# A change to a kernel

A Trainium2 kernel in raw Bass. Each change is traced through the code before it is run; then its result is given, and at the end why.

## The inputs

From the reference program:

~~~python
D_MODEL = 1024
BATCH = 1
SEQ = 256
DEPTH = 2
NSA_HEADS = 8
NSA_GROUPS = 2
NSA_HPG = NSA_HEADS // NSA_GROUPS
NSA_DK = 64
NSA_DV = 64
CMP_BLOCK = 32
CMP_STRIDE = 16
SLC_BLOCK = 64
N_SELECT = 16
WINDOW = 512
MLA_HEADS = 8
MLA_NOPE = 64
MLA_ROPE = 32
MLA_V = 64
MLA_Q_RANK = 384
MLA_KV_RANK = 256
ROPE_THETA = 10000.0
D_FF = 2816
N_MOD = 9
Q_BLOCK = 128
NORM_EPS = 1e-6
IN_SPLITS = (
    NSA_HEADS * NSA_DK,
    NSA_GROUPS * NSA_DK,
    NSA_GROUPS * NSA_DV,
    NSA_GROUPS * NSA_DK,
    NSA_GROUPS * NSA_DV,
    NSA_GROUPS * NSA_DK,
    NSA_GROUPS * NSA_DV,
    3 * NSA_HEADS,
    MLA_Q_RANK,
    MLA_KV_RANK,
    MLA_ROPE,
    2 * D_MODEL,
)
IN_TOTAL = sum(IN_SPLITS)
DEPTH_2 = 1
CONV_WIDTH = 512
CONV_K = 3
N_HEADS = 8
HEAD_DIM = 64
ATTN_WIDTH = N_HEADS * HEAD_DIM
N_GROUPS = 4
EXPERTS_PER_GROUP = 8
N_EXPERTS = N_GROUPS * EXPERTS_PER_GROUP
TOP_K_IN_GROUP = 2
D_EXPERT = 256
EPS = 1e-6
_drawn_inputs = setup_inputs
def setup_inputs(seed=0):
    out = dict(first_inputs(seed))
    for name, value in second_inputs(seed + 1).items():
        if name != "x":
            out[name + "_2"] = value
    return out
def setup_inputs(seed=0):
    import zlib
    import numpy as np
    out = dict(_drawn_inputs(seed))
    spreads = {}
    factors = {'cmpk_pe': 4.185,
     'mla_q_norm': 8.0,
     'mla_kv_norm': 8.0,
     'norm1_w_2': 5.949,
     'b_forget_2': 35.576,
     'q_norm_w_2': 56.18,
     'k_norm_w_2': 54.486,
     'norm2_w_2': 26.826,
     'b_router_group_2': 39.31,
     'b_router_expert_2': 52.04}
    for name, (base, spread) in spreads.items():
        noise = np.random.default_rng([zlib.crc32(name.encode()), seed]).standard_normal(out[name].shape)
        drawn = base * np.exp(spread * noise) if base else spread * noise
        out[name] = __import__('jax').numpy.asarray(drawn.astype(out[name].dtype))
    for name, factor in factors.items():
        out[name] = (out[name] * factor).astype(out[name].dtype)
    return out
~~~

## The kernel

This version passes the check below. Parts that the changes do not touch are left out, as marked.

~~~python
import numpy as np
from contextlib import ExitStack
import concourse.bass as bass
from concourse import mybir
F32 = mybir.dt.float32
F32R = mybir.dt.float32r
BF16 = mybir.dt.bfloat16
ALU = mybir.AluOpType
ACT = mybir.ActivationFunctionType
AX = mybir.AxisListType
P = 128
S = 256
T = S // P
D = 1024
KD = D // P
DEPTH = 2
HEADS = 8
DH = 64
# ... lines 19 to 24 left out
PER_GROUP = EXPERTS // EXPERT_GROUPS
CMP_BLOCK, CMP_STRIDE = 32, 16
# ... lines 27 to 31 left out
BLK = 2048
UNIT = 3 * BLK
# ... lines 34 to 38 left out
HALVES, HALF_BLK = 2, BLK // 2
MOE_F0 = DEPTH * 2 * FFN_UNITS
TILE_GROUPS = EXPERT_GROUPS + 1
IN_LINE, LAST_BEHIND = (0, 1, 2), (-1, 0, 4)
LAST_UNIT = (-1, 0, 3)
PAIRS = 3 * KD // 2
STAGES = 3 * DEPTH + 2
# ... lines 46 to 51 left out
K_ID, K_ONE, K_DIST, K_MASK, K_CMPB, K_COS, K_SIN, K_VALID, K_TRI, K_TIE8, K_TIE4, K_PLACE, K_BASE = np.cumsum(
    [0, 128, 128, 384, 384, 256, 64, 64, 2, 256, 64, 16, 128]).tolist()
K_ALL = K_BASE + EXPERT_GROUPS
V_BADA, V_GAIN, V_N2, V_CONV, V_QN, V_KN, V_BF, V_BR = np.cumsum(
    [0, STAGES * 24, 8 * DEPTH, 8, 12, 1, 1, 8]).tolist()
V_ALL = V_BR + 1
# ... lines 58 to 61 left out
def program(nc, stream, experts, ada, c_rows, consts, vecs, layer_vecs, cmp_w1, fnorm, x_in, out):
    ctx = ExitStack()
    with ctx:
        def sb(name, shape, dt=F32):
            return ctx.enter_context(nc.sbuf_tensor(name, shape, dt))
        def sem(name):
            return ctx.enter_context(nc.semaphore(name))
        raw = sb("raw", [P, UNIT])
        w_hi = sb("w_hi", [P, UNIT], F32R)
        w_lo = sb("w_lo", [P, UNIT], F32R)
        x = sb("x", [P, T, D])
        uT_hi = sb("uT_hi", [P, KD, S], F32R)
        uT_lo = sb("uT_lo", [P, KD, S], F32R)
        gate_bc = sb("gate_bc", [P, D])
        ada_w = sb("ada_w", [P, 2, 2, D])
        mods = sb("mods", [P, 56])
        mods_step, mods_gate = sb("mods_step", [P, 4]), sb("mods_gate", [P, 8])
        cst = sb("cst", [P, K_ALL])
        vec = sb("vec", [P, V_ALL])
        lvec = sb("lvec", [P, L_ALL])
        modf = sb("modf", [P, 24])
        stat = sb("stat", [P, 112])
# ... lines 84 to 106 left out
        def halves(j, place):
            return [(slice(j * BLK + i * HALF_BLK, j * BLK + (i + 1) * HALF_BLK), place[..., i * HALF_BLK:(i + 1) * HALF_BLK])
                    for i in range(HALVES)]
# ... lines 110 to 128 left out
        xn, uTf, diag = at(0, T, D), at(2048, KD, S), at(4096, KD, P)
        diag_mix, diag_hyb = at(5120, KD, P), at(3072, KD, P)
        first_w = [at(5120, 2, D), at(5120 + BLK, 2, D), ada_w[:, 0], ada_w[:, 1], at(5120 + 2 * BLK, 2, D)]
        c_bc, c_next = cmpw[:, 1, 1024:2048], cmpw[:, 0, 1024:2048]
# ... lines 133 to 199 left out
        ACC, GU, HT, SPARE = bank[0:4], bank[4:6], bank[6], bank[7]
        YT = [(bank[4], bank[5]), (bank[6], bank[3])]
        SPREAD = [bank[2], bank[3], bank[5], bank[7]]
        landed = [sem(f"block_landed{r}") for r in range(3)]
        hi_done, split_done = sem("blocks_hi"), sem("blocks_split")
        used = [sem(f"block_used{j}") for j in range(3)]
        far_landed = [sem(f"far_block_landed{r}") for r in range(3)]
        x_landed, cst_landed, vec_landed, fn_landed = sem("x_landed"), sem("cst_landed"), sem("vec_landed"), sem("fn_landed")
        lvec_landed, out_landed = sem("lvec_landed"), sem("out_landed")
        ada_landed = [sem("ada_landed0"), sem("ada_landed1")]
        first_landed = [sem(f"first_landed{i}") for i in range(5)]
        c_landed, c_ready, ada_done, mods_kept, mod_ready = sem("c_landed"), sem("c_ready"), sem("ada_done"), sem("mods_kept"), sem("mod_ready")
        x_ready, ss_done, ms_done, sq_done = sem("x_ready"), sem("ss_done"), sem("ms_done"), sem("sq_done")
        rstd_done, xn_done = sem("rstd_done"), sem("xn_done")
        diag_done, gate_psum, gate_ready = sem("diag_done"), sem("gate_psum"), sem("gate_ready")
        uT_psum, uTf_done_a, uTf_done_v = sem("uT_psum"), sem("uTf_done_a"), sem("uTf_done_v")
        uT_hi_done, uT_ready = sem("uT_hi_done"), sem("uT_ready")
        gu0_done, silu_done, h_done = sem("gu0_done"), sem("silu_done"), sem("h_done")
# ... lines 218 to 244 left out
        xn_hi_done, xn_ready, ys_hi_done = sem("xn_hi_done"), sem("xn_ready"), sem("ys_hi_done")
        sel_ready, count_psum, further_ready, pick_ready = sem("sel_ready"), sem("count_psum"), sem("further_ready"), sem("pick_ready")
        ew_ready, pick_T_psum, pick_T_ready = sem("ew_ready"), sem("pick_T_psum"), sem("pick_T_ready")
        sw_psum = sem("sparse_w_psum")
# ... lines 249 to 255 stand in the diff
        JOBS = NSA_JOBS + MLA_JOBS
        HYB_JOBS = [(3, qt, g) for qt in (1, 0) for g in (0, 1)]
        NJ = len(JOBS)
        K_BANKS = (5, 6, 4, 5)
        GATE_CHUNKS = [[(j // 3, k) for k in ((0, 1, 2), (3, 4, 5), (6, 7))[j % 3]] for j in range(NJ)]
        JOB_SPLITS = {0: (4, 0), 2: (4, 1), 3: (4, 2), 5: (5, 0), 6: (5, 1), 8: (5, 2), 9: (6, 0), 11: (6, 1)}
        def gate_place(i, k):
            at_ = 3 * UNIT + BLK + (i * KD + k) * 512
            return at_ // UNIT, at_ % UNIT
        GATHER_BANKS = (0, 1, 2, 3, 7, 5, 6, 4)
# ... lines 266 to 271 stand in the diff
            if part == "gate1":
                return (1, b + (i // 2 + 1), g0 + i) if i % 2 == 0 else (0, a + (i // 2 + 1), g0 + i)
            if part == "ffn1":
                return [(1, b + (i + 2), g0 + (i * 2 + 2)), (0, a + (i + 2), g0 + (i * 2 + 3))]
# ... lines 276 to 281 left out
        def late_pair(i):
            return (1, 22 * DEPTH + i // 2 + 1, FIRST_PAIRS + LAYER_PAIRS * DEPTH + i) if i % 2 == 0 else (
                0, 14 * DEPTH + i // 2 + 1, FIRST_PAIRS + LAYER_PAIRS * DEPTH + i)
        def expert_place(half, odd, j, order):
# ... lines 286 to 289 left out
            return raw[:, (r - 3) * BLK:(r - 2) * BLK], landed[r - 3], (MOE_U0 + turn_) * 16 + 16
        def after(half, odd):
            return (half, 1) if not odd else (half + 1, 0)
        def f32(ap):
            return ap.bitcast(F32)
        block = ctx.enter_context(nc.Block())
        @block.sync
        def _(sp):
# ... lines 298 to 315 stand in the diff
                        sp.wait_ge(split_done, (i * 3 + r - 2) * HALVES)
                        sp.dma_start(raw[:, r * BLK:(r + 1) * BLK], stream[i * 3 + r]).then_inc(landed[r], 16)
            def load(half, odd, i, j, at_, order=LAST_BEHIND, again=True):
                if again:
                    sp.wait_ge(split_done, ((MOE_U0 + half * 2 + odd) * 3 + order[j] - 5) * HALVES)
                place, sem_, _ = expert_place(half, odd, j, order)
                sp.dma_start(place, experts[at_ + (i * 3 + j)]).then_inc(sem_, 16)
            def load_first(half, at_, again):
                load(half, 0, 0, 0, at_, IN_LINE, again)
                load(half, 0, 0, 1, at_, IN_LINE, again)
                load(half, 1, 1, 0, at_, again=again)
            def load_rest(half, n, at_):
                with sp.Fori(0, n // 2 - 1) as i:
# ... lines 329 to 338 left out
            sp.wait_ge(ada_done, STAGES * PAIRS)
            sp.wait_ge(uc_psum, 2)
            sp.wait_ge(qkn_ms, 1)
# ... lines 342 to 344 left out
            sp.wait_ge(further_ready, 1)
            first_block = sp.value_load(further[0:1, 0:1], min_val=0, max_val=3 * (EXPERTS - PER_GROUP))
            with sp.If(sp.value_load(further[0:1, 1:2], min_val=0, max_val=1) > 0):
                load_first(EXPERTS // 2, first_block, True)
                load_rest(EXPERTS // 2, PER_GROUP, first_block)
                sp.wait_ge(x_ready, 2 * (3 * DEPTH + 5))
            sp.wait_ge(x_ready, 2 * (3 * DEPTH + 4))
            sp.dma_start(out.rearrange("(t p) d -> p t d", p=P), x[:, :, :]).then_inc(out_landed, 16)
            sp.wait_ge(out_landed, 16)
        @block.gpsimd
        def _(pool):
            def load(place, before):
                slot, _, g = place
                pool.wait_ge(ada_done, g - before)
                pool.dma_start(ada_w[:, slot], ada[g]).then_inc(ada_landed[slot], 16)
# ... lines 360 to 374 left out
        def _(act):
            def split(u, js, order=IN_LINE):
                for j in js:
                    r = (order[j] + 3) % 3
                    act.wait_ge(landed[r], (u + (order[j] - r) // 3) * 16 + 16)
                    act.wait_ge(used[j], u + 1)
                    for b, v in halves(j, raw[:, r * BLK:(r + 1) * BLK]):
                        act.activation(w_hi[:, b], v, ACT.Copy).then_inc(hi_done, 1)
            def expert_split(half, odd, js, order=LAST_BEHIND):
                for j in js:
                    place, sem_, count = expert_place(half, odd, j, order)
                    act.wait_ge(sem_, count)
                    act.wait_ge(used[j], half * 2 + (MOE_U0 + odd + 1))
                    for b, v in halves(j, place):
                        act.activation(w_hi[:, b], v, ACT.Copy).then_inc(hi_done, 1)
            def sqrt_ahead(i):
                act.activation(stat[:, 33 + i:34 + i], ones[:, 0:1], ACT.Sqrt)
            def rms_squares(q, late=None):
                for t in range(T):
                    act.wait_ge(x_ready, 2 * q + t + 1)
                    act.activation(xn[:, t], x[:, t], ACT.Square, accum_out=ss[:, t:t + 1]).then_inc(ss_done, 1)
                    act.wait_ge(ms_done, 2 * q + t + 1)
                    act.activation(sq[:, t:t + 1], ms[:, t:t + 1], ACT.Sqrt).then_inc(sq_done, 1)
                    if late is not None:
                        split(late, (t,))
            def norm(q, n, late=None, c_row=None):
                rms_squares(q, late)
                if c_row is not None:
                    act.dma_start(c_bc, c_rows[0]).then_inc(c_landed, 16)
                    act.dma_start(c_next, c_rows[c_row]).then_inc(c_landed, 16)
                act.wait_ge(mod_ready, n + 1)
                for b in range(4):
                    if b % 2 == 0:
                        act.wait_ge(uT_psum, 4 * n + b + 2)
                        for k in (2 * b + 2, 2 * b + 3):
# ... lines 410 to 418 stand in the diff
                    act.activation(c_bc, c_bc, ACT.Silu).then_inc(c_ready, 1)
                    act.activation(c_next, c_next, ACT.Silu).then_inc(c_ready, 1)
            def gate_out(n, h, b):
                act.wait_ge(gate_psum, 2 * n + h + 1)
                act.activation(gate_bc[:, h * 512:(h + 1) * 512], b[:, :], ACT.Copy).then_inc(gate_ready, 1)
            def silu(u, f):
                act.wait_ge(gu0_done, f + 1)
                act.activation(act_g[:, 0], GU[0][:, 0:F_UNIT], ACT.Silu).then_inc(silu_done, 1)
                act.wait_ge(used[1], u + 2)
                act.activation(act_g[:, 1], GU[1][:, 0:F_UNIT], ACT.Silu).then_inc(silu_done, 1)
            def h_split(f):
                act.wait_ge(hT_psum, f + 1)
                act.activation(hT_hi[:, :, :], HT[:, :].rearrange("p (f s) -> p f s", f=2), ACT.Copy).then_inc(hT_hi_done, 1)
            def ffn(u0, f0, n, stage):
                split(u0 + 1, (0,), LAST_BEHIND)
                silu(u0, f0)
# ... lines 435 to 451 left out
            def merge(u0, m):
                split(u0, (2,))
                split(u0 + 1, (0, 1))
                for t in range(T):
                    for b in range(2):
                        act.wait_ge(yT_psum, 4 * m + 2 * t + b + 1)
                        act.activation(yT_hi[:, 4 * b:4 * b + 4, t * P:(t + 1) * P], YT[t][b][:, :].rearrange("p (k s) -> p k s", k=4),
                                       ACT.Copy).then_inc(yT_hi_done, 1)
# ... lines 460 to 464 left out
            def job_exp(j0, jobs, j):
# ... lines 466 to 469 left out
                for h in range(4):
                    v = sc[:, h // 2, h % 2, 0:nk]
                    e = act.activation(v, v, ACT.Exp, bias=nmax[j % 2][:, h:h + 1], accum_out=psum_row[j % 4][:, h:h + 1])
                e.then_inc(exp_done, 1)
            def jobs_run(j0, jobs, beside=lambda j: None):
                job_exp(j0, jobs, 0)
                for j, (kind, qt, g) in enumerate(jobs):
# ... lines 477 to 479 left out
                        act.wait_ge(pv_done, j0 + j - 1)
                    act.activation(pT[j % 2][:, 0], bank[4][:, :].rearrange("p (h q) -> p h q", h=4), ACT.Copy).then_inc(pt_copied_a, 1)
                    if j + 1 < len(jobs):
# ... lines 483 to 497 stand in the diff
                norm(l * 3 + 1, l * 3 + 1)
                for h, b in enumerate((HT, GU[1])):
                    gate_out(l * 3 + 1, h, b)
# ... lines 501 to 503 left out
                act.activation(proj[:, 0, 0:512], bank[0][:, :], ACT.Copy).then_inc(w_evac_a, 1)
                act.activation(proj[:, :, 512:768], bank[2][:, :].rearrange("p (t c) -> p t c", t=T), ACT.Copy).then_inc(w_evac_a, 1)
# ... lines 506 to 516 left out
                act.activation(proj[:, 0, 768:1280], bank[3][:, :], ACT.Copy).then_inc(w_evac_a, 1)
                act.activation(proj[:, :, 1280:1536], bank[5][:, :].rearrange("p (t c) -> p t c", t=T), ACT.Copy).then_inc(w_evac_a, 1)
# ... lines 519 to 521 left out
                act.activation(vsw[:, 0], bank[0][:, 184:440], ACT.Copy).then_inc(w_evac_a, 1)
                split(u_mix + 3, (0,))
                act.wait_ge(lvec_landed, l * 32 + 32)
                for b, cs in enumerate(((0, 1), (2, 3), (4,))):
                    act.wait_ge(cqT_psum, l * 3 + b + 1)
                    for i, c in enumerate(cs):
                        e = act.activation(cqT_hi[:, c], bank[2 + b][:, i * S:(i + 1) * S], ACT.Copy,
                                           scale=lvec[:, L_QN + c:L_QN + c + 1])
                    e.then_inc(cqT_hi_done, 1)
                for b in range(2):
                    act.wait_ge(q_psum, l * 2 + b + 1)
                    act.activation(qT[:, 2 * b:2 * b + 2], bank[5 + b][:, :].rearrange("p (c s) -> p c s", c=2), ACT.Copy,
                                   scale=DH ** -0.5).then_inc(q_ready, 1)
                act.wait_ge(ks_psum, l + 1)
                act.activation(kT[0][:, :, :], bank[0][:, :].rearrange("p (g s) -> p g s", g=2), ACT.Copy).then_inc(ks_ready, 1)
# ... lines 537 to 541 left out
                for b in range(4):
                    act.wait_ge(uq_psum, l * 4 + b + 1)
                    act.activation(q_tok[:, b // 2, 4 * (b % 2):4 * (b % 2) + 4].rearrange("p h c -> p (h c)"), bank[b][:, 0:384],
                                   ACT.Copy).then_inc(uq_copied, 1)
                act.wait_ge(cp_psum, l + 1)
                act.activation(pT_cmp[:, :, :], bank[6][:, :].rearrange("p (a q) -> p a q", a=4), ACT.Copy).then_inc(cp_ready, 1)
                split(u_mix + 3, (1, 2))
                for b in range(4):
                    act.wait_ge(qm_psum, l * 4 + b + 1)
                    act.activation(qkT_m[0:QK, 0, 2 * b:2 * b + 2], bank[b][0:QK, :].rearrange("p (h s) -> p h s", h=2),
                                   ACT.Copy).then_inc(qm_ready, 1)
# ... lines 553 to 564 left out
                for b in range(4):
                    act.wait_ge(oT_psum, l * 4 + b + 1)
                    act.activation(oT_hi[b // 2][:, 2 * (b % 2):2 * (b % 2) + 2], bank[3 + b][:, :].rearrange("p (c s) -> p c s", c=2),
                                   ACT.Copy).then_inc(oT_hi_done, 1)
# ... lines 569 to 572 left out
            act.wait_ge(x_ready, 2 * q6 + 1)
# ... lines 574 to 613 left out
            for b in range(2):
                act.wait_ge(q_psum, DEPTH * 2 + b + 1)
                act.activation(qT_h[:, 2 * b:2 * b + 2], bank[b][:, :].rearrange("p (c s) -> p c s", c=2), ACT.Copy,
                               scale=qk_gain[:, 0:1]).then_inc(q_ready, 1)
            for b in range(2):
                act.wait_ge(kh_psum, b + 1)
                act.activation(kT_h[:, 2 * b:2 * b + 2], bank[2 + 2 * b][:, :].rearrange("p (c s) -> p c s", c=2), ACT.Copy,
                               scale=vec[:, V_KN:V_KN + 1]).then_inc(kh_ready, 1)
# ... lines 622 to 636 left out
            act.activation(logits_T[:, :, :], HT[0:36, 0:S].rearrange("p (t s) -> p t s", t=T), ACT.Identity,
                           bias=vec[0:36, V_BR:V_BR + 1]).then_inc(rT_ready, 1)
# ... lines 639 to 674 left out
            def expert_group(n, beside, first=False, last=False):
                half, halves = n * PER_GROUP // 2, PER_GROUP // 2
# ... lines 677 to 704 left out
        def _(dve):
# ... lines 706 to 711 left out
            def split(u, js, order=IN_LINE):
                for j in js:
                    r = (order[j] + 3) % 3
                    for i, (b, v) in enumerate(halves(j, raw[:, r * BLK:(r + 1) * BLK])):
                        dve.wait_ge(hi_done, (u * 3 + order[j]) * HALVES + i + 1)
                        V.tensor_tensor(w_lo[:, b], v, f32(w_hi[:, b]), ALU.subtract).then_inc(split_done, 1)
            def expert_split(half, odd, js, order=LAST_BEHIND):
                for j in js:
                    place = expert_place(half, odd, j, order)[0]
                    for i, (b, v) in enumerate(halves(j, place)):
                        dve.wait_ge(hi_done, half * (6 * HALVES) + ((MOE_U0 + odd) * 3 + order[j]) * HALVES + i + 1)
                        V.tensor_tensor(w_lo[:, b], v, f32(w_hi[:, b]), ALU.subtract).then_inc(split_done, 1)
            def rms(q, t):
                c = slice(t, t + 1)
                dve.wait_ge(ss_done, 2 * q + t + 1)
                V.tensor_scalar(ms[:, c], ss[:, c], 1.0 / D, EPS, ALU.mult, ALU.add).then_inc(ms_done, 1)
# ... lines 728 to 730 left out
            def ada_pair(place, dst, c=c_bc):
                slot, count, _ = place
                w = ada_w[:, slot]
                dve.wait_ge(ada_landed[slot], count * 16)
                for i in range(2):
                    e = V.tensor_tensor_reduce(w[:, i], w[:, i], c, 1.0, 0.0, ALU.mult, ALU.add, dst[:, i:i + 1])
                e.then_inc(ada_done, 1)
            def modulation(n, src, gain=None):
                link(V.tensor_tensor(modf[:, 0:16], src, vec[:, bass.ds(V_BADA + n * 24, 16)], ALU.add))
                e = V.tensor_scalar(modf[:, 8:16], modf[:, 8:16], 1.0, None, ALU.add)
                if gain is not None:
                    link(e)
                    e = V.tensor_tensor(modf[:, 8:16], modf[:, 8:16], gain, ALU.mult)
                e.then_inc(mod_ready, 1)
# ... lines 745 to 749 left out
            def norm_tile(q, t):
                rms(q, t)
                V.tensor_scalar(xn[:, t], x[:, t], rstd[:, t:t + 1], None, ALU.mult).then_inc(xn_done, 1)
            def norm(q, n, tiles=range(T), late=None):
                for t in tiles:
                    norm_tile(q, t)
                dve.wait_ge(mod_ready, n + 1)
                for b in (0, 2):
                    dve.wait_ge(uT_psum, 4 * n + b + 1)
                    for k in (2 * b, 2 * b + 1):
                        e = V.tensor_scalar(uTf[:, k], ACC[b][:, (k % 2) * S:(k % 2) * S + S], modf[:, 8 + k:9 + k], modf[:, k:k + 1],
                                            ALU.mult, ALU.add)
                    e.then_inc(uTf_done_v, 1)
                for b in range(4):
                    dve.wait_ge(uT_hi_done, 4 * n + b + 1)
                    V.tensor_tensor(uT_lo[:, 2 * b:2 * b + 2], uTf[:, 2 * b:2 * b + 2], f32(uT_hi[:, 2 * b:2 * b + 2]),
                                    ALU.subtract).then_inc(uT_ready, 1)
                if late is not None:
                    split(late, (1,))
            def hidden(f):
                for t in range(T):
                    dve.wait_ge(silu_done, f * 2 + t + 1)
                    V.tensor_tensor(hid[:, t], act_g[:, t], GU[t][:, F_UNIT:2 * F_UNIT], ALU.mult).then_inc(h_done, 1)
            def h_split(f):
                dve.wait_ge(hT_hi_done, f + 1)
                V.tensor_tensor(hT_lo[:, :, :], HT[:, :].rearrange("p (f s) -> p f s", f=2), f32(hT_hi[:, :, :]),
                                ALU.subtract).then_inc(hT_ready, 1)
            def x_update(n, done, banks=ACC, between=lambda: None, gates=True):
                for t in range(T):
# ... lines 779 to 789 left out
                    V.tensor_tensor(xt, xt, upd[:, t], ALU.add).then_inc(x_ready, 1)
            def ffn1(l, u0, f0, n):
                stage = l * 3
                split(u0 + 1, (0,), LAST_BEHIND)
                ada_pair(pair_place(l, "gate1", 0), mods_gate[:, 0:2])
# ... lines 795 to 807 stand in the diff
                    ada_pair(places[1], mods_step[:, 2:4])
                    hidden(f0 + i)
                    split(u0 + i + 1, (1,), LAST_BEHIND)
# ... lines 811 to 817 stand in the diff
                gate(stage + 1, mods[:, 16:24], diag=diag_mix)
                for j in range(2):
                    ada_pair(pair_place(l, "end1", j), mods[:, 36 + 2 * j:38 + 2 * j])
                split(u0 + n - 1, (2,), LAST_UNIT)
                hidden(f0 + n - 1)
                h_split(f0 + n - 1)
                split(u0 + n, (1,))
                x_update(stage, (used[2], u0 + n + 1))
            def ffn2(l, u0, f0, n):
                stage = l * 3 + 2
                split(u0 + 1, (0,), LAST_BEHIND)
                dve.wait_ge(c_ready, l * 2 + 3)
                ada_pair(pair_place(l, "gate2", 0), mods_gate[:, 0:2])
# ... lines 831 to 847 stand in the diff
                    ada_pair(place, mods_step[:, 0:2], c_next)
                    unit(i)
# ... lines 850 to 856 stand in the diff
                split(u0 + n - 1, (2,), LAST_UNIT)
                hidden(f0 + n - 1)
                h_split(f0 + n - 1)
                split(u0 + n, (1,))
                x_update(stage, (used[2], u0 + n + 1))
            def merge(u0, m, stage, gates, following, between, more=True):
                split(u0, (2,))
                for t in range(T):
                    dve.wait_ge(pa_psum, 2 * m + t + 1)
                    for h in range(2):
                        e = V.tensor_tensor(y[:, t, h * 512:(h + 1) * 512], gates[h][:, t], ACC[2 * t + h][:, :], ALU.mult)
                    e.then_inc(ya_done, 1)
                    split(u0 + 1, (t,))
                for t in range(T):
                    dve.wait_ge(pb_psum, 2 * m + t + 1)
                    for h in range(2):
                        e = V.tensor_tensor(ytmp[:, t, h], gates[2 + h][:, t], ACC[2 * t + h][:, :], ALU.mult)
                    link(e)
                    yt = y[:, t].rearrange("p (h c) -> p h c", h=2)
                    V.tensor_tensor(yt, yt, ytmp[:, t], ALU.add).then_inc(y_ready, 1)
                    if t == 1:
                        split(u0 + 2, (0,))
                    for b in range(2):
                        dve.wait_ge(yT_hi_done, 4 * m + 2 * t + b + 1)
                        V.tensor_tensor(yT_lo[:, 4 * b:4 * b + 4, t * P:(t + 1) * P], YT[t][b][:, :].rearrange("p (k s) -> p k s", k=4),
                                        f32(yT_hi[:, 4 * b:4 * b + 4, t * P:(t + 1) * P]), ALU.subtract).then_inc(yT_ready, 1)
# ... lines 883 to 890 left out
            def job_bias(j0, jobs, j):
                kind, qt, g = jobs[j]
                nk = (qt + 1) * P
                sc, sp = scores[j % 2], bank[0:2]
# ... lines 895 to 911 left out
            def job_out(j0, jobs, j):
# ... lines 913 to 927 left out
                else:
# ... lines 929 to 933 left out
                    for a in range(2):
                        e = V.tensor_tensor(ov[:, a], ov[:, a], tv[:, a], ALU.add)
                    link(e)
            def jobs_run(j0, jobs, beside=lambda j: None):
                job_bias(j0, jobs, 0)
                for j, (kind, qt, g) in enumerate(jobs):
# ... lines 940 to 946 left out
                        job_out(j0, jobs, j - 1)
                job_out(j0, jobs, len(jobs) - 1)
            def first_pair(st):
# ... lines 950 to 984 stand in the diff
                split(u_mix + 1, (0, 1))
                dve.wait_ge(w_done, l * 7 + 1)
                V.tensor_copy(proj[:, 1, 0:512], bank[1][:, :]).then_inc(w_evac_v, 1)
                split(u_mix + 1, (2,))
                dve.wait_ge(lat_ss, l * 4 + 4)
                V.tensor_scalar(lms[:, 0:2], lss[:, 0:2], 1.0 / Q_RANK, EPS, ALU.mult, ALU.add)
                V.tensor_scalar(lms[:, 2:4], lss[:, 2:4], 1.0 / KV_RANK, EPS, ALU.mult, ALU.add).then_inc(lat_ms, 1)
# ... lines 992 to 1023 left out
                for k in range(2):
                    place_k = lvec[:, L_PE + CMP_STRIDE * k:L_PE + CMP_STRIDE * (k + 1)].unsqueeze(2).to_broadcast([P, CMP_STRIDE, N_CMP])
                    for g in range(GROUPS):
                        tok = cT[:, 2 * k + g].rearrange("p (n j) -> p j n", j=CMP_STRIDE)
# ... lines 1028 to 1044 left out
                V.tensor_tensor(p_cmp[:, :, 0:N_CMP], p_cmp[:, :, 0:N_CMP], cmax.unsqueeze(2).to_broadcast([P, 16, N_CMP]),
                                ALU.subtract).then_inc(cs_ready, 1)
# ... lines 1047 to 1070 left out
                V.tensor_tensor(q_tok[:, :, :, NOPE + H2:QK], rope_b[:, :, :, 0:H2], rope_a[:, :, :, H2:ROPE], ALU.add).then_inc(rope_done, 1)
# ... lines 1072 to 1291 left out
            def expert_group(n, i, beside, first=False, last=False):
                half, halves = n * PER_GROUP // 2, PER_GROUP // 2
# ... lines 1294 to 1307 left out
            def sparse_out(n):
                for h in range(2):
                    dve.wait_ge(ys_hi_done, 2 * n + h + 1)
                    V.tensor_tensor(y_lo[:, h * 512:(h + 1) * 512], ACC[h][:, :], f32(y_hi[:, h * 512:(h + 1) * 512]),
                                    ALU.subtract).then_inc(ys_ready, 1)
# ... lines 1313 to 1328 left out
        def _(pe):
            def release(s_):
                pe.matmul(SPARE[:, 64:65], zeros[:, 0:P], zeros[:, 0:1], start=True, stop=True, skip_group_check=True).then_inc(s_, 1)
            def carry_waits():
                pe.matmul(SPARE[:, 64:65], zeros[:, 0:P], zeros[:, 0:1], start=True, stop=True, skip_group_check=True)
            def keep_warm(n, dst):
                for _ in range(n):
                    pe.matmul(dst, zeros[:, 0:P], zeros[:, 0:dst.shape[1]], start=True, stop=True, skip_group_check=True)
            def need(u, seen, off, n, order=IN_LINE):
                for h in range(off // HALF_BLK, (off + n - 1) // HALF_BLK + 1):
                    if h not in seen:
                        pe.wait_ge(split_done, (u * 3 + order[h // HALVES]) * HALVES + h % HALVES + 1)
                        seen.add(h)
            def mm3(dst, xh, xl, off, n, first, last):
                pe.matmul(dst, xh, w_hi[:, off:off + n], start=first, stop=False, skip_group_check=True)
                pe.matmul(dst, xh, w_lo[:, off:off + n], start=False, stop=False, skip_group_check=True)
                return pe.matmul(dst, xl, w_hi[:, off:off + n], start=False, stop=last, skip_group_check=True)
            def tok(t):
                return slice(t * P, (t + 1) * P)
            def columns(u, ncol, b0, off0=0, close=(0, 1, 2), first_of=None):
                seen, n2 = set(), ncol - 512
                m = None
                for k in range(KD):
                    off = off0 + k * ncol
                    need(u, seen, off, ncol)
                    if first_of is not None and k % 2 == 0:
                        pe.wait_ge(uT_ready, 4 * first_of + k // 2 + 1)
# ... lines 1356 to 1361 left out
                    for j in close:
                        if k < KD - 1 and off < (j + 1) * BLK <= off + ncol:
                            m.then_inc(used[j], 1)
# ... lines 1365 to 1368 left out
            def norm(n, q):
                keep_warm(16, GU[0][:, :])
                pe.wait_ge(x_ready, 2 * q + 2)
                for t in range(T):
                    pe.wait_ge(xn_done, 2 * q + t + 1)
                    for b in range(4):
                        for k in (2 * b, 2 * b + 1):
                            m = pe.transpose(ACC[b][:, (k % 2) * S + t * P:(k % 2) * S + (t + 1) * P], xn[:, t, k * P:(k + 1) * P], ident)
                        if t == T - 1:
                            m.then_inc(uT_psum, 1)
# ... lines 1379 to 1381 left out
            def gate_up(u, first_of=None, middle=None):
                seen = set()
                order = [(k, t) for k in range(KD) for t in range(T)] if first_of is None else [(k, t) for t in range(T) for k in range(KD)]
                for k, t in order:
                    if middle is not None and (k, t) == (KD // 2, 0):
                        middle()
                    need(u, seen, k * 512, 512, LAST_BEHIND if first_of is None else IN_LINE)
                    if first_of is not None and t == 0 and k % 2 == 0:
                        pe.wait_ge(uT_ready, 4 * first_of + k // 2 + 1)
                    m = mm3(GU[t][:, :], uT_hi[:, k, tok(t)], uT_lo[:, k, tok(t)], k * 512, 512, k == 0, k == KD - 1)
                    if k == KD - 1 and t == 0:
# ... lines 1393 to 1398 stand in the diff
                    for c in range(2):
                        m = pe.transpose(HT[:, c * S + t * P:c * S + (t + 1) * P], hid[:, t, c * P:(c + 1) * P], ident)
                m.then_inc(hT_psum, 1)
            def down(u, f, last=False):
                pe.wait_ge(hT_ready, f + 1)
                need(u, set(), 2 * BLK, BLK, LAST_UNIT if last else LAST_BEHIND)
                for t, c in [(t, c) for t in range(T) for c in range(2)]:
                    for h in range(2):
                        m = mm3(ACC[2 * t + h][:, :], hT_hi[:, c, tok(t)], hT_lo[:, c, tok(t)], 2 * BLK + c * D + h * 512, 512,
                                False, last and c == 1)
                    if last and (t, c) == (0, 1):
# ... lines 1410 to 1418 stand in the diff
                    turn(f0 + i - 1)
                    gate_up(u0 + i)
                    down(u0 + i - 1, f0 + i - 1)
                def finish():
                    down(u0 + n - 2, f0 + n - 2)
                    pe.wait_ge(gate_ready, 2 * nn + 1)
                    gate(nn, 1, SPARE)
                gate(nn, 0, SPARE)
                turn(f0 + n - 2)
                gate_up(u0 + n - 1, middle=finish)
                turn(f0 + n - 1)
                down(u0 + n - 1, f0 + n - 1, last=True)
            def half_product(lhs, chunks, closes, ready, done, late=lambda: None):
                seen = {}
                for t in range(T):
                    pe.wait_ge(*ready[t])
                    for k, (u, off) in enumerate(chunks):
# ... lines 1436 to 1440 left out
                        if t == T - 1 and k in closes:
                            e.then_inc(used[closes[k]], 1)
# ... lines 1443 to 1450 left out
            def merge(u0, m, close2):
# ... lines 1452 to 1456 left out
                seen = {}
                for half in range(2):
                    for t in range(T):
                        for k in range(4 * half, 4 * half + 4):
# ... lines 1461 to 1472 left out
                            elif t == T - 1 and k % 2 == 1:
                                e.then_inc(used[off // BLK], 1)
                            elif (t, k) == (T - 1, 6) and close2:
                                e.then_inc(used[2], 1)
# ... lines 1477 to 1515 left out
            def jobs_run(j0, v0, jobs, beside=lambda j: None):
                nv = 0
                sc_job(j0, jobs, 0)
                for j, (kind, qt, g) in enumerate(jobs):
# ... lines 1520 to 1527 left out
                    for kt in range(qt + 1):
                        for h in range(4):
                            m = pe.transpose(bank[4 + kt][:, h * P:(h + 1) * P], scores[j % 2][:, h // 2, h % 2, tok(kt)], ident)
# ... lines 1531 to 1537 left out
                    m = pe.transpose(dst[0:parts, t * P:(t + 1) * P], src(t, cols), ident)
                return m
            pe.wait_ge(first_ready, 1)
            for s_ in used:
# ... lines 1542 to 1548 stand in the diff
                    gate(l * 3 + 1, h, b, diag_mix)
                for m in range(2):
                    if m == 1:
                        pe.wait_ge(gate_ready, l * 6 + 4)
# ... lines 1553 to 1560 left out
                for c in range(5):
                    m = turn_rows(bank[2 + c // 2][:, (c % 2) * S:(c % 2) * S + S], src, slice(C_CQ + c * P, C_CQ + c * P + P))
# ... lines 1563 to 1618 left out
                seen = set()
# ... lines 1620 to 1668 left out
                seen = {m: set() for m in (3, 4, 5)}
# ... lines 1670 to 1789 left out
            def sparse_gate_up(u, n, i, first=False):
                seen = set()
# ... lines 1792 to 1901 left out
def kernel(**inputs):
# ... lines 1903 to 1954 left out
    for u0, n in ffn_starts:
# ... lines 1956 to 1964 left out
    ada = np.ascontiguousarray(w_ada.reshape(STAGES, D, PAIRS, 2, P).transpose(0, 2, 4, 3, 1).reshape(STAGES * PAIRS, P, 2, D))
# ... lines 1966 to 2000 left out
~~~

## The check

Each version is built for the chip and then run in the instruction-level simulator with its race detector on. The run must end, and the outputs must be finite and agree with the reference within bounds. A version can fail by a data race, a semaphore race, a deadlock, NaN or inf, wrong values, a read of memory that it has not written, or a refusal by the build. The simulator fills memory that was never written with NaN and refuses most reads of bytes that still belong to an earlier tile.

## Change 1, to the kernel above

~~~diff
--- before.py
+++ after.py
@@ -249,7 +249,7 @@
         us_psum, usf_done_a, usf_done_v, us_hi_done, us_ready = (
             sem("us_psum"), sem("usf_done_a"), sem("usf_done_v"), sem("us_hi_done"), sem("us_ready"))
         ys_psum, ys_ready, spread_done = sem("ys_psum"), sem("ys_ready"), sem("spread_done")
-        first_ready = sem("first_ready")
+        first_ready, first_mod, first_uTf = sem("first_ready"), sem("first_mod"), sem("first_uTf")
         first_tile = sem("first_tile")
         NSA_JOBS = [(k, qt, g) for k in (0, 1) for qt in (1, 0) for g in (0, 1)]
         MLA_JOBS = [(2, qt, g) for qt in (1, 0) for g in (0, 1)]
@@ -266,6 +266,7 @@
         far = [ada_w[:, i].rearrange("p k c -> p (k c)") for i in range(2)] + [cmpw[:, 1]]
         LAYER_PAIRS = 3 * PAIRS
         FIRST_PAIRS = 8
+        FIRST_ORDER = (0, 4, 1, 5, 2, 6, 3, 7)
         def pair_place(l, part, i):
             g0 = FIRST_PAIRS + l * LAYER_PAIRS
             a, b = l * 14, l * 22
@@ -298,18 +299,19 @@
             def load_unit0(j):
                 sp.dma_start(raw[:, j * BLK:(j + 1) * BLK], stream[j]).then_inc(landed[j], 16)
             sp.dma_start(c_bc, c_rows[0]).then_inc(c_landed, 16)
-            for st in range(FIRST_PAIRS):
+            sp.dma_start(x[:, :, :], x_in.rearrange("(t p) d -> p t d", p=P)).then_inc(x_landed, 16)
+            sp.dma_start(cst[:, 0:K_DIST], consts[:, 0:K_DIST]).then_inc(cst_landed, 16)
+            for st, pair in enumerate(FIRST_ORDER):
                 slot = st % len(first_w)
                 if st >= len(first_w):
                     sp.wait_ge(ada_done, st - len(first_w) + 1)
-                sp.dma_start(first_w[slot], ada[st]).then_inc(first_landed[slot], 16)
-                if st == 1:
-                    sp.dma_start(x[:, :, :], x_in.rearrange("(t p) d -> p t d", p=P)).then_inc(x_landed, 16)
-                    sp.dma_start(cst[:, :], consts).then_inc(cst_landed, 16)
+                sp.dma_start(first_w[slot], ada[pair]).then_inc(first_landed[slot], 16)
+                if st == 0:
                     sp.dma_start(vec[:, :], vecs).then_inc(vec_landed, 16)
-                if st in (2, 3):
-                    load_unit0(st - 2)
+                if st in (1, 3):
+                    load_unit0(st // 2)
             load_unit0(2)
+            sp.dma_start(cst[:, K_DIST:], consts[:, K_DIST:]).then_inc(cst_landed, 16)
             def load_stream(first, end):
                 with sp.Fori(first, end) as i:
                     for r in range(3):
@@ -410,9 +412,9 @@
                             e = act.activation(uTf[:, k], ACC[b + 1][:, (k % 2) * S:(k % 2) * S + S], ACT.Identity,
                                                scale=modf[:, 8 + k:9 + k], bias=modf[:, k:k + 1])
                         e.then_inc(uTf_done_a, 1)
-                        act.wait_ge(uTf_done_v, 2 * n + b // 2 + 1)
+                        act.wait_ge(uTf_done_v, 2 * (n - 1) + b // 2 + 1)
                     else:
-                        act.wait_ge(uTf_done_a, 2 * n + b // 2 + 1)
+                        act.wait_ge(uTf_done_a, 2 * (n - 1) + b // 2 + 1)
                     act.activation(uT_hi[:, 2 * b:2 * b + 2], uTf[:, 2 * b:2 * b + 2], ACT.Copy).then_inc(uT_hi_done, 1)
                 if c_row is not None:
                     act.wait_ge(c_landed, c_row * 32 + 48)
@@ -483,15 +485,28 @@
                         job_exp(j0, jobs, j + 1)
             act.wait_ge(c_landed, 16)
             act.activation(c_bc, c_bc, ACT.Silu).then_inc(c_ready, 1)
-            for j in range(2):
-                act.wait_ge(landed[j], 16)
-                for b, v in halves(j, raw[:, j * BLK:(j + 1) * BLK]):
-                    act.activation(w_hi[:, b], v, ACT.Copy).then_inc(hi_done, 1)
             act.wait_ge(cst_landed, 16)
+            sqrt_ahead(0)
+            rms_squares(0)
+            act.wait_ge(uT_psum, 4)
+            for b in range(4):
+                act.wait_ge(first_mod, b + 1)
+                for c in (2 * b, 2 * b + 1):
+                    e = act.activation(uTf[:, c], ACC[b][:, (c % 2) * S:(c % 2) * S + S], ACT.Identity,
+                                       scale=modf[:, 8 + c:9 + c], bias=modf[:, c:c + 1])
+                e.then_inc(first_uTf, 1)
+                act.wait_ge(first_uTf, b + 1)
+                act.activation(uT_hi[:, 2 * b:2 * b + 2], uTf[:, 2 * b:2 * b + 2], ACT.Copy).then_inc(uT_hi_done, 1)
+                if b < 2:
+                    act.wait_ge(landed[b], 16)
+                    for w, v in halves(b, raw[:, b * BLK:(b + 1) * BLK]):
+                        act.activation(w_hi[:, w], v, ACT.Copy).then_inc(hi_done, 1)
+            act.wait_ge(cst_landed, 32)
             for l in range(DEPTH):
                 u_mix = l * LAYER_UNITS + FFN_UNITS
-                sqrt_ahead(0)
-                norm(l * 3, l * 3)
+                if l:
+                    sqrt_ahead(0)
+                    norm(l * 3, l * 3)
                 act.dma_start(lvec[:, :], layer_vecs[l]).then_inc(lvec_landed, 16)
                 act.dma_start(cmpw[:, :, 0:CMP_STRIDE * DH], cmp_w1[l]).then_inc(lvec_landed, 16)
                 ffn(l * LAYER_UNITS, l * 2 * FFN_UNITS, FFN_UNITS, l * 3)
@@ -795,13 +810,13 @@
                 hidden(f0)
                 split(u0 + 1, (1,), LAST_BEHIND)
                 split(u0, (2,), LAST_BEHIND)
+                h_split(f0)
                 for j in (1, 2, 3):
                     ada_pair(pair_place(l, "gate1", j), mods_gate[:, 2 * j:2 * j + 2])
                 dve.wait_ge(ada_done, pair_place(l, "gate1", 3)[2] + 1)
                 gate(stage, mods_gate[:, :], 0.5)
                 with dve.Fori(1, n - 1) as i:
                     places = pair_place(l, "ffn1", i)
-                    h_split(f0 + i - 1)
                     dve.wait_ge(mods_kept, l * 17 + i)
                     ada_pair(places[0], mods_step[:, 0:2])
                     split(u0 + i + 1, (0,), LAST_BEHIND)
@@ -811,7 +826,7 @@
                     dve.wait_ge(ada_done, places[1][2] + 1)
                     V.tensor_copy(mods[:, bass.ds((i - 1) * 4, 4)], mods_step[:, :]).then_inc(mods_kept, 1)
                     split(u0 + i, (2,), LAST_BEHIND)
-                h_split(f0 + n - 2)
+                    h_split(f0 + i)
                 split(u0 + n, (0,), LAST_BEHIND)
                 dve.wait_ge(mods_kept, l * 17 + 10)
                 modulation(stage + 1, mods[:, 0:16])
@@ -831,17 +846,18 @@
                 hidden(f0)
                 split(u0 + 1, (1,), LAST_BEHIND)
                 split(u0, (2,), LAST_BEHIND)
+                h_split(f0)
                 for j in (1, 2, 3):
                     ada_pair(pair_place(l, "gate2", j), mods_gate[:, 2 * j:2 * j + 2])
                 dve.wait_ge(ada_done, pair_place(l, "gate2", 3)[2] + 1)
                 gate(stage, mods_gate[:, :], 0.5)
                 def unit(i):
-                    h_split(f0 + i - 1)
                     split(u0 + i + 1, (0,), LAST_BEHIND)
                     hidden(f0 + i)
                     split(u0 + i + 1, (1,), LAST_BEHIND)
                 unit(1)
                 split(u0 + 1, (2,), LAST_BEHIND)
+                h_split(f0 + 1)
                 with dve.Fori(2, n - 1) as i:
                     place = pair_place(l, "ffn2", i)
                     dve.wait_ge(mods_kept, l * 17 + (i + 8))
@@ -850,7 +866,7 @@
                     dve.wait_ge(ada_done, place[2] + 1)
                     V.tensor_copy(mods[:, bass.ds(i * 2 + 36, 2)], mods_step[:, 0:2]).then_inc(mods_kept, 1)
                     split(u0 + i, (2,), LAST_BEHIND)
-                h_split(f0 + n - 2)
+                    h_split(f0 + i)
                 split(u0 + n, (0,), LAST_BEHIND)
                 dve.wait_ge(mods_kept, l * 17 + 18)
                 modulation(stage + 1, mods[:, 40:56], gain=vec[:, bass.ds(V_GAIN + l * 8, 8)])
@@ -950,35 +966,49 @@
                 w = first_w[st % len(first_w)]
                 dve.wait_ge(first_landed[st % len(first_w)], 16 * (st // len(first_w)) + 16)
                 for i in range(2):
-                    e = V.tensor_tensor_reduce(w[:, i], w[:, i], c_bc, 1.0, 0.0, ALU.mult, ALU.add,
-                                               mods[:, 40 + 2 * st + i:41 + 2 * st + i])
+                    col = 40 + 2 * FIRST_ORDER[st] + i
+                    e = V.tensor_tensor_reduce(w[:, i], w[:, i], c_bc, 1.0, 0.0, ALU.mult, ALU.add, mods[:, col:col + 1])
                 e.then_inc(ada_done, 1)
+            def first_modulation(b):
+                dve.wait_ge(ada_done, 2 * b + 2)
+                shift, scale = slice(2 * b, 2 * b + 2), slice(8 + 2 * b, 10 + 2 * b)
+                e = V.tensor_tensor(modf[:, shift], mods[:, 40 + 2 * b:42 + 2 * b], vec[:, V_BADA + 2 * b:V_BADA + 2 * b + 2], ALU.add)
+                if b == 3:
+                    e.then_inc(mod_ready, 1)
+                V.scalar_tensor_tensor(modf[:, scale], mods[:, 48 + 2 * b:50 + 2 * b], 1.0,
+                                       vec[:, V_BADA + 8 + 2 * b:V_BADA + 10 + 2 * b], ALU.add, ALU.add).then_inc(first_mod, 1)
+            def first_split(j):
+                for i, (b, v) in enumerate(halves(j, raw[:, j * BLK:(j + 1) * BLK])):
+                    dve.wait_ge(hi_done, j * HALVES + i + 1)
+                    V.tensor_tensor(w_lo[:, b], v, f32(w_hi[:, b]), ALU.subtract).then_inc(split_done, 1)
+            def first_lo(b):
+                dve.wait_ge(uT_hi_done, b + 1)
+                V.tensor_tensor(uT_lo[:, 2 * b:2 * b + 2], uTf[:, 2 * b:2 * b + 2], f32(uT_hi[:, 2 * b:2 * b + 2]),
+                                ALU.subtract).then_inc(uT_ready, 1)
             V.memset(zeros[:, :], 0.0).then_inc(first_ready, 1)
             V.memset(mods_step[:, :], 0.0).then_inc(mods_kept, 1)
+            dve.wait_ge(x_landed, 16)
+            V.memset(stat[:, 0:2], 0.0).then_inc(x_ready, 2)
+            for t in range(T):
+                norm_tile(0, t)
             dve.wait_ge(c_ready, 1)
-            first_pair(0)
-            first_pair(1)
-            dve.wait_ge(x_landed, 16)
-            dve.wait_ge(cst_landed, 16)
             dve.wait_ge(vec_landed, 16)
-            V.memset(stat[:, 0:2], 0.0).then_inc(x_ready, 2)
-            for j in range(2):
-                first_pair(2 + j)
-                b = slice(j * BLK, (j + 1) * BLK)
-                for i, (b, v) in enumerate(halves(j, raw[:, b])):
-                    dve.wait_ge(hi_done, j * HALVES + i + 1)
-                    V.tensor_tensor(w_lo[:, b], v, f32(w_hi[:, b]), ALU.subtract).then_inc(split_done, 1)
-            first_pair(4)
-            norm_tile(0, 0)
-            for st in range(5, FIRST_PAIRS):
-                first_pair(st)
-            dve.wait_ge(ada_done, FIRST_PAIRS)
-            modulation(0, mods[:, 40:56])
+            for b in range(4):
+                first_pair(2 * b)
+                if b:
+                    first_lo(b - 1)
+                first_pair(2 * b + 1)
+                first_modulation(b)
+                if b < 2:
+                    first_split(b)
+            first_lo(3)
+            dve.wait_ge(cst_landed, 32)
             links_before = links[0]
             for l in range(DEPTH):
                 links[:] = [0, l * CHAIN_PER_LAYER + links_before]
                 u_mix = l * LAYER_UNITS + FFN_UNITS
-                norm(l * 3, l * 3, (1,))
+                if l:
+                    norm(l * 3, l * 3, (1,))
                 ffn1(l, l * LAYER_UNITS, l * 2 * FFN_UNITS, FFN_UNITS)
                 norm(l * 3 + 1, l * 3 + 1)
                 split(u_mix, (2,))
@@ -1393,6 +1423,19 @@
                         m.then_inc(gu0_done, 1)
                     if t == T - 1 and k in (3, 7):
                         m.then_inc(used[k // 4], 1)
+            def first_gate_up():
+                seen = set()
+                for k in range(KD):
+                    if k % 2 == 0:
+                        keep_warm(8, SPARE[:, 0:512])
+                        pe.wait_ge(uT_ready, k // 2 + 1)
+                    need(0, seen, k * 512, 512, IN_LINE)
+                    for t in range(T):
+                        m = mm3(GU[t][:, :], uT_hi[:, k, tok(t)], uT_lo[:, k, tok(t)], k * 512, 512, k == 0, k == KD - 1)
+                        if (k, t) == (KD - 1, 0):
+                            m.then_inc(gu0_done, 1)
+                    if k in (3, 7):
+                        m.then_inc(used[k // 4], 1)
             def turn(f):
                 pe.wait_ge(h_done, f * 2 + 2)
                 for t in range(T):
@@ -1410,9 +1453,10 @@
                         m.then_inc(first_tile, 1)
                 m.then_inc(used[2], 1)
             def ffn(u0, f0, n, nn):
-                pe.wait_ge(mod_ready, nn + 1)
-                keep_warm(12, GU[0][:, :])
-                gate_up(u0, nn)
+                if nn > 0:
+                    pe.wait_ge(mod_ready, nn + 1)
+                    keep_warm(12, GU[0][:, :])
+                    gate_up(u0, nn)
                 for b in range(4):
                     pe.matmul(ACC[b][:, :], zeros[:, 0:P], zeros[:, :], start=True, stop=False, skip_group_check=True)
                 with pe.Fori(1, n - 1) as i:
@@ -1542,7 +1586,13 @@
                 release(s_)
             for l in range(DEPTH):
                 u_mix = l * LAYER_UNITS + FFN_UNITS
-                norm(l * 3, l * 3)
+                if l == 0:
+                    pe.wait_ge(cst_landed, 16)
+                    norm(0, 0)
+                    first_gate_up()
+                    pe.wait_ge(cst_landed, 32)
+                else:
+                    norm(l * 3, l * 3)
                 ffn(l * LAYER_UNITS, l * 2 * FFN_UNITS, FFN_UNITS, l * 3)
                 norm(l * 3 + 1, l * 3 + 1)
                 for h, b in enumerate((HT, GU[1])):
~~~

### Trace

1. Hunks in order.
- H1: new semaphores `first_mod`, `first_uTf`.
- H2: constant `FIRST_ORDER`.
- H3 (SP): `x` loads earlier. `cst` loads in two DMAs, `0:K_DIST` early and `K_DIST:` last, both on `cst_landed`. `ada` pairs follow `FIRST_ORDER`. The `vec` and `load_unit0` positions move.
- H4 (ACT `norm`): waits on `uTf_done_v` and `uTf_done_a` use `n - 1`.
- H5 (ACT prologue): norm 0 inlined; touches `uTf`, `uT_hi`, `ACC[0..3]`, `modf`, `w_hi`; waits `cst_landed` 16, later 32.
- H6-H9 (DVE `ffn1`, `ffn2`): each `h_split` moves to the end of its unit.
- H10 (DVE prologue): `first_modulation`, `first_split`, `first_lo`, both `norm_tile(0, t)`; `norm(0, 0, (1,))` dropped.
- H11 (PE): `first_gate_up`, with `keep_warm` into `SPARE[:, 0:512]`.
- H12 (PE `ffn`): opening skipped for `nn == 0`.
- H13 (PE): `cst_landed` waits 16 and 32 around `norm(0, 0)` and `first_gate_up()`.

2. H3, the slots. There are five `first_w` slots. st 0..4 use slots 0..4, and st 5, 6, 7 reuse slots 0, 1, 2 after `sp.wait_ge(ada_done, st - len(first_w) + 1)` = 1, 2, 3. `first_pair(st)` waits 16 for st < 5 and 32 for st ≥ 5. The second DMA on a slot is issued only after the reader of the first has finished, so each value has one meaning. `load_unit0(st // 2)` gives units 0 and 1 at st 1 and 3; unit 2 follows the loop.

3. H3, `cst_landed`. Two DMAs now add 16 each:
- D1: `sp.dma_start(cst[:, 0:K_DIST], ...).then_inc(cst_landed, 16)`.
- D2: `sp.dma_start(cst[:, K_DIST:], ...).then_inc(cst_landed, 16)`.

The waits at 16 are `act.wait_ge(cst_landed, 16)` and `pe.wait_ge(cst_landed, 16)`. Can increments of D2 help meet them? That depends on whether D2's issue is ordered after D1's completion.

SP never waits on `cst_landed`. Between D1 and D2 its waits are `ada_done` ≥ 1, 2, 3. The third means `first_pair(2)` is done on DVE. The DVE chain before it is memsets, `x_landed`, `norm_tile(0, 0)`, `norm_tile(0, 1)`, `c_ready`, `vec_landed`, pairs 0 and 1, `first_modulation(0)`, `first_split(0)`, pair 2. The old `dve.wait_ge(cst_landed, 16)` is removed, so any order must come through ACT.

4. Through ACT. `rms(0, 0)` has `dve.wait_ge(ss_done, 2 * q + t + 1)` = 1. `ss_done` is raised by the Square in `rms_squares(0)`, which ACT issues after `act.wait_ge(cst_landed, 16)`. The chain is: ACT's wait passes, Square, `ss_done`, DVE norm tile, `first_pair(0)`, `ada_done` 1, SP continues, D2. When ACT passes 16, D2 has not been issued, so only D1 can have supplied the count. ACT's wait is closed.

5. Through PE. Is PE's wait at 16 passed before D2 is issued? `first_split(0)` waits `hi_done` ≥ 1. ACT raises that at b = 0 of its loop, after `act.wait_ge(uT_psum, 4)`. `uT_psum` comes from the transposes of PE's `norm(0, 0)`, behind `pe.wait_ge(cst_landed, 16)`. `first_split(0)` precedes `first_pair(2)`, whose increment makes `ada_done` 3. SP needs 3 at st = 7, before D2. So both waits at 16 are passed before D2 exists. The Trainium skill, "DMA: Bandwidth & Descriptors", warns that two DMAs in flight on one semaphore can fill each other's count; these two are never in flight together. The waits at 32 need both in full.

6. Who reads `cst` early? `K_DIST` = 256 covers `K_ID` (0:128) and `K_ONE` (128:256). PE's `ident` and ACT's `ones[:, 0:1]` are read after the 16 wait. Their definitions are left out; the names match those columns. All three engines wait for 32 before the layer body. The new DVE prologue lines never read `cst`.

7. H10, columns. Pair p lands at `40 + 2 * FIRST_ORDER[st]`.
- b = 0: pairs 0, 4, columns 40:42 and 48:50.
- b = 2: pairs 2, 6, columns 44:46 and 52:54.
- b = 3: pairs 3, 7, columns 46:48 and 54:56.

These match `mods[:, 40 + 2b:42 + 2b]` and `mods[:, 48 + 2b:50 + 2b]`. `dve.wait_ge(ada_done, 2 * b + 2)` orders the same-engine read after the reductions. The scale is (mods + 1) + bias, equal up to rounding to the old (mods + bias) + 1. `first_mod` sits on the second instruction, the later of the two `modf` writers on DVE's in-order queue. `mod_ready` gets one increment at b = 3, so later waits `n + 1` keep their values. `links_before` is read after the prologue, so losing `modulation(0)`'s `link` is absorbed.

8. Deadlock among prologues?
- DVE: `x_ready` 2, norm tiles with ACT's squares, `xn_done` 2.
- PE reaches `uT_psum` 4.
- b = 0: `first_mod` 1, then ACT makes `uT_hi_done` 1 and `hi_done` 2. `landed[0]` is issued at st = 1 with no wait. DVE makes `split_done` 2.
- b = 1: pairs 2, 3 are ungated; `landed[1]` is issued at st = 3; `split_done` 4.
- b = 2: slot 4, then st = 5, which needs `ada_done` 1.
- b = 3: st = 6, 7 need 2 and 3, already met.

No cycle forms.

9. Counts. The prologue leaves `uT_psum` 4, `uT_hi_done` 4, `uT_ready` 4, `xn_done` 2, `ss_done` 2, as before. `uTf_done_v` and `uTf_done_a` get nothing for n = 0, so for n = 1, b = 0 the wait is `2 * 0 + 0 + 1` = 1, the first increment. Other waiters on these two semaphores, if any, stand in lines left out.

10. H5, hazards. `uTf` = `at(2048, KD, S)` spans 2048..4096, `xn` 0..2048, and `first_w` starts at 5120, so they are disjoint. ACT's `first_uTf` wait orders its own read of `uTf`. ACT reads `ACC[b]` after all four `uT_psum` increments. PE's zeroing matmul into `ACC[b]` follows `first_gate_up`, which waits `uT_ready` 4, itself behind ACT's last `ACC[3]` read.

11. H11. `keep_warm` writes bank 7, which no printed prologue line on ACT or DVE touches; 512 fp32 columns fill exactly one bank. `GU[0]` and `GU[1]` are banks 4 and 5, each opened with `start` at k = 0. `need` waits `split_done` 1, 2, 3, 4 at k = 0, 2, 4, 6. The increments are `gu0_done` on (7, 0), `used[0]` on (3, 1) and `used[1]` on (7, 1), one each, matching `gate_up`.

12. H6-H9. `h_split(f0 + i)` waits on ACT's `h_split`, which waits on PE's `turn(f0 + i)`, which needs `h_done` from `hidden(f0 + i)`, already issued. In PE's loop `turn(f0)` comes first and needs only `hidden(f0)`. For the late trip, `gate(nn, 0, SPARE)` precedes `turn(f0 + n - 2)` and needs DVE's `gate(stage, ...)`, issued before the loop. In the old loop of `ffn1`, and inside `unit(i)` in `ffn2`, the call moves across only a `mods_kept` wait and an `ada_pair`; no split is crossed, so ACT's order is met as before. The first move puts `h_split(f0)` ahead of the gate pairs and `gate`; `turn(f0)` depends on neither. `ffn2` covers f0, f0 + 1, then i = 2..n − 2, and f0 + n − 1: every index once. ACT's `ffn` body is left out.

13. Weighing. No printed line yields a fault. The riskiest new item is the shared `cst_landed`; it is closed by `sp.wait_ge(ada_done, ...)` = 3 at st = 7, which sits behind both waits at 16. The remaining risk is a semaphore-race report on that chain, then an order in unseen lines. The version is expected to pass.

Verdict before the run: it passes the check (chance of passing: 66 in 100).

### Result

The version passed the check. It also gave the right result on a Trainium2 chip.

## Why change 1 passed

A near version deadlocked:

~~~text
DeadlockException: Deadlock detected!
simulate(): machine quiescent with 49 timeline(s) still parked — deadlock:
  core 0 I-2634: parked on SemWait { wait: SyncWait { sync_type: semaphore, id: 103, ant_name: Some("blocks_hi"), wait_mode: sem_ge_imm, wait_value: Some(1), wait_reg: None }, receive_overhead_ns: 7 }
  core 0 I-483: parked on SemWait { wait: SyncWait { sync_type: semaphore, id: 126, ant_name: Some("ada_done"), wait_mode: sem_ge_imm, wait_value: Some(8), wait_reg: None }, receive_overhead_ns: 8 }
[cut]
~~~

From that version to this one:

~~~diff
--- before.py
+++ after.py
@@ -1588,7 +1588,8 @@
                 u_mix = l * LAYER_UNITS + FFN_UNITS
                 if l == 0:
-                    pe.wait_ge(cst_landed, 32)
+                    pe.wait_ge(cst_landed, 16)
                     norm(0, 0)
                     first_gate_up()
+                    pe.wait_ge(cst_landed, 32)
                 else:
                     norm(l * 3, l * 3)
~~~

The fragile place is the split load of `cst`. The second DMA, `cst[:, K_DIST:]`, is issued after the `FIRST_ORDER` loop, whose last wait is `ada_done` ≥ 3. That count needs `first_pair(2)`, which follows `first_split(0)` on DVE. `first_split(0)` needs `hi_done`, which ACT raises only after `act.wait_ge(uT_psum, 4)`, so after PE's `norm(0, 0)`.

The deciding rule comes from the code: PE may wait for 32 only after `norm(0, 0)`. `pe.wait_ge(cst_landed, 16)` keeps this, with the wait for 32 behind `first_gate_up()`.

The near version waited for 32 before `norm(0, 0)`. Then PE waits for the second DMA, SP for `ada_done` 3, DVE for `hi_done`, ACT for `uT_psum`: a cycle. The message shows I-2634 parked on `blocks_hi` ≥ 1, which matches `first_split(0)`. I-483 is parked on `ada_done` ≥ 8, likely the Pool `load`, a bystander. PE's and SP's entries fall outside the printed part.

The same chain makes the value 16 unambiguous. The Trainium skill, "DMA: Bandwidth & Descriptors", warns that two DMAs in flight on one semaphore can fill each other's count. Here ACT and PE both pass 16 before the second DMA is issued.

The trace in hindsight. Steps 4 and 5 decided it. Step 5 traced PE's wait, `uT_psum` 4, `hi_done`, `first_split(0)` and `ada_done` 3, the chain that closes into a cycle in the near version. Step 12 is false on one point. In the old loop of `ffn1`, `h_split(f0 + i - 1)` already stood ahead of the `mods_kept` wait and the `ada_pair`, so from the second trip on the move crosses only the loop edge. It crosses that wait and pair only in `ffn2`. Step 2 misnames what `load_unit0(j)` loads: blocks 0, 1 and 2 of `stream`, not three units. Neither slip changes the verdict.

Steps 6, 7, 9, 11 and 12 rested on left-out lines: the definitions of `ident` and `ones`, `link` and `links`, other waiters on `uTf_done_v` and `uTf_done_a`, other users of bank 7, and ACT's `ffn` body. The pass settles these for the check, and also step 13's doubt about a semaphore-race report on `cst_landed`. The chip run gave the right result separately.

To carry over. When one load is split into two DMAs on one semaphore and the second is issued behind waits, check for each waiter that a wait for the full count does not stand upstream of the second DMA's issue. Check also that each wait for the partial count is passed before that issue, or that the second DMA's issue is ordered after the first's completion.
